# A change to a kernel

A Trainium2 kernel in raw Bass. Each change is traced through the code before it is run; then its result is given, and at the end why.

## The inputs

From the reference program:

~~~python
D_MODEL = 1024
BATCH = 1
SEQ = 2048
DEPTH = 1
DEC_BATCH = 8
DEC_SEQ = 1
PAST_LEN = 2048
PAGE_SIZE = 128
HEAD_DIM_A = 64
N_HEADS_A = D_MODEL // 128
N_KV_A = N_HEADS_A // 4
GROUP_A = N_HEADS_A // N_KV_A
WIDTH_A = N_HEADS_A * HEAD_DIM_A
WINDOW = 128
BLOCK_Q = 128
ROT_DIM = HEAD_DIM_A // 4
ROPE_THETA = 500000.0
HEAD_DIM_B = 128
N_HEADS_B = D_MODEL // 256
WIDTH_B = N_HEADS_B * HEAD_DIM_B
CHUNK_B = 64
EPS = 1e-6
PROJ_SIZES = [WIDTH_A, N_KV_A * HEAD_DIM_A, N_KV_A * HEAD_DIM_A, WIDTH_A,
              WIDTH_B, WIDTH_B, WIDTH_B, WIDTH_B]
D_IN = sum(PROJ_SIZES)
SPLIT_POINTS = [int(s) for s in np.cumsum(PROJ_SIZES)[:-1]]
kernel_name = 'hybrid_swa_sink_hgrn2_gated_merge_adaln_step'
_drawn_inputs = setup_inputs
def setup_inputs(seed: int = 0) -> dict:
    key = jax.random.key(seed)
    ks = jax.random.split(key, 24)
    f32 = jnp.float32
    nrm = lambda k, shape, s: jax.random.normal(k, shape, f32) * s
    D = D_MODEL
    return {
        'x_prompt': nrm(ks[0], (BATCH, SEQ, D), 1.0),
        'x_sample': nrm(ks[1], (DEC_BATCH, DEC_SEQ, D), 1.0),
        'cache_win_k': nrm(ks[2], (DEPTH, DEC_BATCH, WINDOW, N_KV_A, HEAD_DIM_A), 1.0),
        'cache_win_v': nrm(ks[3], (DEPTH, DEC_BATCH, WINDOW, N_KV_A, HEAD_DIM_A), 1.0),
        'state_hgrn': nrm(ks[4], (DEPTH, DEC_BATCH, N_HEADS_B, HEAD_DIM_B, HEAD_DIM_B), 0.3),
        'c_prompt': nrm(ks[5], (BATCH, D), 1.0),
        'c_sample': nrm(ks[6], (DEC_BATCH, D), 1.0),
        'w_ada': nrm(ks[7], (DEPTH, D, 3 * D), 0.5 * D ** -0.5),
        'b_ada': nrm(ks[8], (DEPTH, 3 * D), 0.02),
        'norm_g': 1.0 + nrm(ks[9], (DEPTH, D), 0.05),
        'w_in': nrm(ks[10], (DEPTH, D, D_IN), D ** -0.5),
        'q_norm_g': 1.0 + nrm(ks[11], (DEPTH, HEAD_DIM_A), 0.05),
        'k_norm_g': 1.0 + nrm(ks[12], (DEPTH, HEAD_DIM_A), 0.05),
        'sinks': nrm(ks[13], (DEPTH, N_HEADS_A), 0.5),
        'lb_logits': nrm(ks[14], (DEPTH + 1, WIDTH_B), 0.5),
        'o_norm_g': 1.0 + nrm(ks[15], (DEPTH, HEAD_DIM_B), 0.05),
        'w_merge': nrm(ks[16], (DEPTH, D, 2 * D), D ** -0.5),
        'b_merge': nrm(ks[17], (DEPTH, 2 * D), 0.1),
        'w_proj_a': nrm(ks[18], (DEPTH, WIDTH_A, D), WIDTH_A ** -0.5),
        'w_proj_b': nrm(ks[19], (DEPTH, WIDTH_B, D), WIDTH_B ** -0.5),
        'w_out': nrm(ks[20], (DEPTH, D, D), D ** -0.5),
    }
def setup_inputs(seed=0):
    import zlib
    import numpy as np
    out = dict(_drawn_inputs(seed))
    spreads = {}
    factors = {'q_norm_g': 27.185, 'sinks': 200.0, 'o_norm_g': 5.297, 'b_merge': 6.126}
    for name, (base, spread) in spreads.items():
        noise = np.random.default_rng([zlib.crc32(name.encode()), seed]).standard_normal(out[name].shape)
        drawn = base * np.exp(spread * noise) if base else spread * noise
        out[name] = __import__('jax').numpy.asarray(drawn.astype(out[name].dtype))
    for name, factor in factors.items():
        out[name] = (out[name] * factor).astype(out[name].dtype)
    return out
~~~

## The kernel

This version passes the check below. Parts that the changes do not touch are left out, as marked.

~~~python
import numpy as np
import concourse.bass as bass
from concourse import mybir
from contextlib import ExitStack
F32, F32R, I32, U8 = mybir.dt.float32, mybir.dt.float32r, mybir.dt.int32, mybir.dt.uint8
ALU, ACT, AX = mybir.AluOpType, mybir.ActivationFunctionType, mybir.AxisListType
D, SEQ, NS = 1024, 2048, 8
TB, NIT = 512, 4
P, KT, NT = 128, D // 128, TB // 128
HB = 4
DH, G, M4 = 64, 2, 4
EPS = 1e-6
NEG = -1e30
C_QA, C_KA, C_VA, C_ZA, C_QB, C_FB, C_IB, C_ZB = 0, 512, 640, 768, 1280, 1792, 2304, 2816
V_ADA, V_NG, V_BM, V_LB0, V_LB1, V_OG, NV = 0, 24, 32, 48, 52, 56, 57
def _merges():
    out = [(c, j) for j in range(4) for c in ("ga", "gb")]
    for j in range(8):
        out += [("pa", j), ("pb", j)] + ([("ga", j + 2), ("gb", j + 2)] if 1 < j < 6 else [])
    return out
UNITS = ([("B", t) for t in range(NT)] + [("A", t) for t in range(NT)] + [("za", m) for m in range(4)]
         + [("f", h) for h in range(4)] + [("qb", h) for h in range(4)] + [("ib", t) for t in range(NT)] + [("zb", h) for h in range(4)]
         + _merges()
         + [(o, t) for o in ("o0", "o1") for t in range(NT)])
NU = len(UNITS)
UIX = {u: n for n, u in enumerate(UNITS)}
OUT_COLS = {"o0": (0, 4), "o1": (4, 4)}
BLOCKS = ([("q", 3), ("k", 0), ("v", 0)] + [("q", m) for m in range(3)] + [("za", m) for m in range(4)]
# ... lines 29 to 31 left out
NB = len(BLOCKS)
BIX = {u: n for n, u in enumerate(BLOCKS)}
NSLOT, NRAW = 6, 3
SLOT = [n % NSLOT for n in range(22)] + [4, 5, 2, 3]
SLOT[18:22] = [0, 1, 2, 3]
SLOT += [n % NSLOT for n in range(24)] + list(range(8))
def unit_blocks(u):
    kind, j = UNITS[u]
    if kind == "A":
        return [BIX[("q", m)] for m in range(3)]
    if kind == "B":
        return [BIX[("q", 3)], BIX[("k", 0)], BIX[("v", 0)]]
    if kind == "ib":
        return [BIX[("ib", h)] for h in range(4)]
    if kind in OUT_COLS:
        c, n = OUT_COLS[kind]
        return [BIX[("out", c + i)] for i in range(n)]
    return [BIX[("pa" if kind == "pb" else kind, j)]]
FIRST_UNIT, FINAL_UNIT = {}, {}
# ... lines 51 to 54 left out
GROUPS = {0: [["q3", "k0", "v0"], ["q0", "q1", "q2"], ["za0", "za1", "za2", "za3"], ["f0", "f1", "f2", "f3"],
# ... lines 56 to 60 left out
GROUPS = {it: [[BIX[(n[:-1], int(n[-1]))] for n in g] for g in gs] for it, gs in GROUPS.items()}
EARLY = {BIX[n]: v for n, v in {("q", 3): .5, ("k", 0): .5, ("v", 0): 1, ("q", 0): 2, ("q", 1): 2.5,
                                ("q", 2): 3}.items()}
OUT_AT = (56.5, 57.5, 58, 59.5, 60.5, 61, 61.5, 62.5)
SPOT, HOLDER, ATTACH, BURST_AT = [], [], {}, {}
COST = {"A": 3, "B": 3, "pa": 2, "pb": 2}
BEGIN = [0]
# ... lines 68 to 97 left out
SIDE, USES, BANK, PARTS = {}, {b: [] for b in ("XA", "XB", "XC", "XD")}, {}, {}
def put(it, u, hf, task, a, bank=None, key=None):
    SIDE.setdefault((it, u, hf), []).append((task, a, bank, key or (it, task, a)))
# ... lines 101 to 103 left out
SAMPLE_SLOT = {}
S_AT, PV_AT = (18, 20, 22, 25, 27, 30, 32, 35), (24, 29, 34, 38)
BAND = 160
def at_half(it, n, *rest):
    put(it, n // 2, n % 2, *rest)
put(0, 0, 0, "xturn", 2)
put(0, 0, 1, "xturn", 3)
for it in range(NIT):
# ... lines 112 to 117 left out
    if it < 2:
        for _n, _g in enumerate(GROUPS[it]):
            for _b in _g:
                _s = BURST_AT[it * NB + _b] - it * NU
# ... lines 122 to 124 left out
    for _t in range(NT):
        put(it, 2 + _t, 0, "qtB", _t, "XB" if _t % 2 else "XA")
        put(it, 6 + _t, 0, "qtA", _t, "XB" if _t % 2 else "XA")
    put(it, 3, 1, "rsk", 0)
    put(it, 5, 1, "kt", 0, "XA")
    put(it, 7, 1, "rsq", 0)
    for _n in range(8):
        at_half(it, S_AT[_n], "S", _n, "XA")
        at_half(it, S_AT[_n] + 1, "norm", _n)
    for _t in range(NT):
        at_half(it, PV_AT[_t], "PVa", _t, "XA")
        at_half(it, PV_AT[_t], "PV", _t, "XB")
        if _t < 3:
            at_half(it, PV_AT[_t], "turn", 2 * _t + 2)
    if it == 0:
        put(0, 20, 0, "dg", 3, "XA", (0, "dg", 0))
    else:
        for _h in range(HB):
            at_half(it, (35, 38, 38, 40)[_h], "dg", _h, "XC", (it, "dg", 0))
    for _l in range(7):
        at_half(it, 42 + 2 * _l, "level", _l, "XA" if _l % 2 else "XB")
    for _t in range(NT):
        put(it, 28 + _t, 0, "KT", _t, "XC")
        put(it, 28 + _t, 1, "o", _t, "XB")
        put(it, 28 + _t, 1, "st", _t, "XA")
    put(it, 32, 0, "onorm", 0)
    for _t in range(NT):
        at_half(it, 67 + _t, "yT", _t, "XB" if _t % 2 else "XA")
    if it < NIT - 1:
        for _n, _t in enumerate((2, 3, 0, 1)):
            put(it, (40, 41, 46, 47)[_n], 1, "xst", _t)
        put(it, 50, 1, "rstd", 0)
        for _t in range(NT):
            put(it, (55, 56, 62, 63)[_t], 1, "sx_", _t)
            put(it, (60, 61, 63, 64)[_t], 1, "xT", _t, "XB" if _t % 2 else "XA")
            put(it, (61, 62, 64, 65)[_t], 0, "hh", _t)
    if it == 0:
# ... lines 162 to 169 left out
    if it == 1:
# ... lines 171 to 175 left out
        for _n in range(6):
            _s = SAMPLE_SLOT[(1, _n)] + 1
            put(1, int(_s), int(2 * _s) % 2, "sx", _n, "XC")
            if _n >= 4:
                _s += 1 + (_n == 4)
                put(1, int(_s), int(2 * _s) % 2, "sOT", _n - 4, "XC")
for it in range(NIT):
    for u in range(NU):
        for hf in (0, 1):
            for _task, _a, _bank, _key in SIDE.get((it, u, hf), []):
                if _bank:
                    if _key not in BANK:
                        BANK[_key] = _bank
                        USES[_bank].append(_key)
                    PARTS.setdefault(_key, []).append((_task, _a))
USE = {key: n for b in USES for n, key in enumerate(USES[b])}
AFTER_SCORES = {UIX[("f", 0)]: (UIX[("f", 0)], 1), UIX[("f", 1)]: (UIX[("f", 1)], 1), UIX[("f", 3)]: (UIX[("f", 3)] + 1, 0)}
SUMMED = {a: n + 1 for n, a in enumerate((2, 3, 6, 7, 8, 9, 10))}
TH = {(c, j): j for c in ("za", "f", "zb") for j in range(4)}
TH.update({(c, j): (4, 6, 0, 2, 0, 2, 0, 2)[j] + (c == "gb") for j in range(8) for c in ("ga", "gb")})
TH_PREV, _last = {}, {}
for _it in range(NIT):
    for _u in UNITS:
        if _u in TH:
            if TH[_u] in _last:
                TH_PREV[(_it,) + _u] = _last[TH[_u]]
            _last[TH[_u]] = (_it,) + _u
SEMS = (["D0_full", "D1_full", "D0_free", "D1_free"] + [f"X{c}_{w}" for c in "ABCD" for w in ("full", "free")]
        + [f"w_in{n}" for n in range(NRAW)] + ["w_hi", "w_lo", "burst", "th_full", "kk", "sq", "ssq", "qa", "k_sc",
           "lvl", "dgp", "at0", "smax", "p_exp", "p_norm", "kst", "on", "yf", "yh", "yl", "y7f", "y7h", "y7l", "x_in0", "x_in1", "xst", "rstd",
           "xn", "h_hi", "h_lo", "grow", "s_rows", "s_th", "s_sq8", "s_sc", "s_exp", "s_p", "ckv", "s_oT",
           "s_f", "s_ib", "esel", "s_sq", "s_yb", "s_y", "s_o", "s_o1", "s_win", "s_st_out", "xsr"]
        + ["vr"] + [f"xr{t}" for t in range(NT)] + [f"out{t}" for t in range(NT)] + [f"s_st{b}" for b in range(NS)]
        + [f"ada{k}" for k in range(2 * KT)] + [f"gw{p}" for p in range(4)]
        + ["p_late", "p_load0", "p_load1", "p_load2", "p_load3", "p_load4", "p_c", "p_T", "p_xs", "p_mod", "hm", "p_vec", "p_lb", "p_exp0", "p_rows", "p_scale", "p_x2",
           "p_x3", "p_bg", "fin", "act_step", "dve_step", "pool_step"])
def h_tiles(it, t):
    return 8 + 4 * it + t + 1 if it >= 0 else 2 * t + 2
class Eng:
    def __init__(self, eng, own, sems):
        self.e, self.own, self.sems = eng, own, sems
        self.n, self.seen, self.at = {}, {}, None
    def wait_ge(self, name, n):
        if n > self.seen.get(name, 0):
            self.e.wait_ge(self.sems[name], n)
            self.seen[name] = n
    def done(self, ins, name=None, at=None, by=1):
        name = name or self.own
        self.n[name] = self.n.get(name, 0) + by
        ins.then_inc(self.sems[name], by)
        self.at = (name, at or self.n[name])
    def settle(self):
        self.wait_ge(*self.at)
    def unit_full(self, it, u):
        self.wait_ge(f"D{u % 2}_full", (it * NU + u) // 2 + 1)
    def unit_left(self, it, kind, j):
        u = UIX[(kind, j)]
        self.wait_ge(f"D{u % 2}_free", (it * NU + u) // 2 + 1)
    def leave(self, ins, it, u):
        self.done(ins, f"D{u % 2}_free", (it * NU + u) // 2 + 1)
    def full(self, *key):
        self.wait_ge(f"{BANK[key]}_full", USE[key] + 1)
    def freed(self, *key):
        self.wait_ge(f"{BANK[key]}_free", USE[key] + 1)
    def free(self, ins, *key):
        self.done(ins, f"{BANK[key]}_free", USE[key] + 1)
def build(nc, A, O):
    ctx = ExitStack()
    with ctx:
        def sb(name, shape, dt=F32):
            return ctx.enter_context(nc.sbuf_tensor(name, shape, dt))
# ... lines 247 to 255 left out
        shift, gscale = sb("shift", [P, KT, 9]), sb("gscale", [P, KT, 9])
        gate_bc, gate_s = sb("gate_bc", [P, D]), sb("gate_s", [P, KT, NS])
        bm_half = sb("bm_half", [P, 16])
        lbt = sb("lbt", [P, 6, HB])
# ... lines 260 to 269 left out
        for n in ("hi", "lo"):
            first = ExitStack()
            first.enter_context(nc.sbuf_tensor(f"six_{n}", [P, NSLOT * KT * P], F32))
            half = first.enter_context(nc.sbuf_tensor(f"s_st_{n}", [P, NS // 2, HB * P], F32))
# ... lines 274 to 276 left out
            wide_w.append(sb(f"w_{n}_t", [P, NSLOT + 2, KT, P], F32R))
        st_a, w_hi, st_b, w_lo = wide_w
        ya_hi, ya_lo = (w[:, NSLOT:].rearrange("p s k c -> p (s k c)").rearrange("p (m n) -> p m n", m=4) for w in (w_hi, w_lo))
        R1 = sb("x_or_AT", [P, 2048])
        x_t = R1[:, :].rearrange("p (s n) -> p s n", s=2)
        AT = R1[:, :].rearrange("p (h n) -> p h n", h=HB)
# ... lines 283 to 286 left out
        PT = R23[:, M4 * BAND:3 * M4 * BAND].rearrange("p (g m k) -> p g m k", g=G, m=M4)
# ... lines 288 to 291 left out
        qa, q3 = (yf[:, :, c:c + w].rearrange("p s (n d) -> p s n d", d=DH) for c, w in ((0, 384), (384, 128)))
        acc = sb("acc_t", [P, TB])
        kst = sb("kst_t", [P, HB, P])
        hS, yS = sb("hS_or_yS", [P, KT, 32]), sb("cT_or_ab", [P, KT, 32])
        srow = sb("srow", [P, TB])
        first = ExitStack()
        rowsS = first.enter_context(nc.sbuf_tensor("rowsS", [8, 1280], F32))
# ... lines 299 to 310 left out
        sza = first.enter_context(nc.sbuf_tensor("silu_za", [P, 4, TB], F32))
        ibtok = first.enter_context(nc.sbuf_tensor("ibtok", [P, NT, HB * P], F32))
# ... lines 313 to 315 left out
        xr = first.enter_context(nc.sbuf_tensor("xr", [P, NT, D], F32))
# ... lines 317 to 319 left out
        qq = first.enter_context(nc.sbuf_tensor("qq", [P, HB, TB], F32))
        ff = first.enter_context(nc.sbuf_tensor("ff", [P, HB, TB], F32))
        kk = first.enter_context(nc.sbuf_tensor("kk", [P, HB, TB], F32))
        qT = first.enter_context(nc.sbuf_tensor("qT_or_szb", [P, M4, TB], F32))
        first.close()
        szb = qT
        y_hi, y_lo = sb("y_hi_t", [P, KT, TB], F32R), sb("y_lo_t", [P, KT, TB], F32R)
        def thx(kind, j):
            n = TH[(kind, j)]
            return th[:, n, :] if n < 4 else (R2, R3)[n // 2 - 2][:, TB * (n % 2):TB * (n % 2) + TB]
        def f32(ap):
            return ap.bitcast(F32)
        esel = sb("esel", [P, NS], F32R)
        sm = sb("sm", [P, 688])
        def small(n, start=[0]):
            a = sm[:, start[0]:start[0] + n]
            start[0] += n
            return a
# ... lines 338 to 346 left out
        def part(n, start=[0]):
            a = sS[:, start[0]:start[0] + n]
            start[0] += n
            return a
# ... lines 351 to 359 left out
        for b, w in (("D0", 512), ("D1", 512), ("XA", 1024), ("XB", 1024), ("XC", 512), ("XD", 512)):
            pb[b] = ctx.enter_context(nc.psum_tensor(f"ps_{b}", [P, w], F32))
        XA, XB, XC, XD = (pb[b] for b in ("XA", "XB", "XC", "XD"))
        S = {n: ctx.enter_context(nc.semaphore("s_" + n)) for n in SEMS}
        def flat(t, n):
            return t.rearrange("p h n -> p (h n)")[:, 0:n]
# ... lines 366 to 377 left out
        def block_dmas(n):
# ... lines 379 to 392 left out
            src, c0 = ((w_in, base[kind] + P * j) if kind in base else
                       (w_out, P * j) if kind == "out" else (w_merge, P * j + (D if kind == "gb" else 0)))
            return [(dst, src[:, c0:c0 + P].rearrange("(k p) c -> p k c", p=P))]
        came, _c = [], [0] * NRAW
        for n in range(NIT * NB):
            _c[n % NRAW] += 16 * len(block_dmas(n))
            came.append(_c[n % NRAW])
        bursts = {}
        for it in (0, 1):
# ... lines 402 to 407 left out
        def _(sp):
            s = Eng(sp, "none", S)
            def load(dst, src, name, **kw):
                s.done(sp.dma_start(dst, src, **kw), name, by=16)
            load(ident[:, :], A["c_ident"], "p_load0")
            load(misc[:, :], A["c_misc"], "p_load0")
            load(R2[0:8, :], A["c_sample"], "p_load0")
            load(R2[8:9, :], A["c_prompt"], "p_load0")
            def ada_load(k, h):
                load(ada[k].rearrange("p (s h n) -> p s h n", s=2, h=2)[:, :, h],
                     A["w_ada"][0, P * k:P * k + P, 0:2 * D].rearrange("p (s h n) -> p s h n", s=2, h=2)[:, :, h], f"ada{KT * h + k}")
            for t in range(NT):
                load(x_p[t], x[P * t:P * t + P, :], ("x_in0", "x_in1", "p_x2", "p_x3")[t])
            load(xs_row, xs, "p_load1")
            for r0, r1, n in ((V_ADA, V_NG, "b_ada"), (V_NG, V_BM, "norm_g"), (V_BM, V_LB0, "b_merge"),
                              (V_LB0, V_OG, "lb_logits")):
                load(vrow[r0:r1], A[n].rearrange("a (r c) -> (a r) c", c=P), "p_load1")
            load(vrow[V_OG:NV], A["o_norm_g"], "p_load1")
            for k in range(KT):
                ada_load(k, 0)
            def weights(n):
                if n >= NRAW:
                    s.wait_ge("w_lo", n - NRAW + 1)
                    if n - NRAW in bursts:
                        s.wait_ge(*bursts[n - NRAW])
                for dst, src in block_dmas(n):
                    load(dst, src, f"w_in{n % NRAW}")
            def x_tile(it, t):
                load(x_t[:, t % 2], x[(it + 1) * TB + P * t:(it + 1) * TB + P * t + P, :], f"x_in{t % 2}")
            later = {}
            for it in range(NIT):
                b0 = it * NU
                if it < NIT - 1:
                    later.setdefault(b0 + 33, []).append(("xst", it, 0))
                    later.setdefault(b0 + 43, []).append(("x01", it, 0))
                    later.setdefault(b0 + 60, []).append(("x23", it, 2))
                    later.setdefault(b0 + 61, []).append(("x23", it, 3))
                later.setdefault(b0 + 5, []).append(("vr", it, 0))
                later.setdefault(b0 + 59, []).append(("xr", it, 0))
                for t in range(NT):
                    if it == NIT - 1:
                        later.setdefault(b0 + 60 + t, []).append(("out1", it, t))
                    later.setdefault(b0 + 64 + t, []).append(("out", it, t))
# ... lines 451 to 454 left out
            for b in range(NS):
                later.setdefault(NU + b + 2, []).append(("sso", 1, b))
            later.setdefault(NU + 57, []).append(("xsr", 1, 0))
            later.setdefault(2 * NU + 2, []).append(("ys", 1, 0))
            events = [(u, e) for u in sorted(later) for e in later[u]]
            def event(what, it, a):
                if what == "xst":
                    s.full(it, "o", 3)
                    x_tile(it, 2), x_tile(it, 3)
                elif what == "vr":
                    s.wait_ge("sq", 8 * it + NT)
                    if it == 0:
                        s.wait_ge("p_scale", 1)
                        s.full(0, "gm", 0)
                    for t in range(NT):
                        s.wait_ge(f"out{t}", 16 * it)
                    for j in (1, 2, 3):
                        n = P - 32 * j
                        load(vr[0:n, j - 1], vtok[32 * j:P, 0:NT, :], "vr")
                        load(vr[n:P, j - 1], vtok[0:32 * j, 1:NT + 1, :], "vr")
                elif what == "x01":
                    s.wait_ge("xst", 8 + 8 * it + 4)
                    x_tile(it, 0), x_tile(it, 1)
                elif what == "x23":
                    s.full(it, "xT", a - 2)
                    x_tile(it, a)
                elif what == "xr":
                    s.unit_full(it, 59)
                    for t in range(NT):
                        r0 = it * TB + P * t
                        load(xr[:, t, :], x[r0:r0 + P, :], f"xr{t}")
                elif what == "out":
                    s.wait_ge("s_o", 4 * it + a + 1)
                    r0 = it * TB + P * a
                    c0 = 512 if it == NIT - 1 else 0
                    load(O[0][0, r0:r0 + P, c0:D], xr[:, a, c0:D], f"out{a}")
                elif what == "out1":
                    s.wait_ge("s_o1", a + 1)
                    r0 = it * TB + P * a
                    load(O[0][0, r0:r0 + P, 0:512], xr[:, a, 0:512], f"out{a}")
                elif what == "win":
                    for n, src in ((5, A["cache_win_k"]), (6, A["cache_win_v"])):
                        load(O[n][0, :, 0:P - 1], src[0, :, 1:P], "fin")
                elif what == "ckv":
                    s.full(0, "PV", 3)
                    s.wait_ge("s_rows", 1)
                    s.unit_left(0, "pb", 1)
                    if a == 0:
                        for n, src in ((5, qkS[:, 512:640]), (6, vS)):
                            load(O[n][0, :, P - 1].rearrange("b g d -> b (g d)"), src, "s_win")
                    else:
                        s.full(0, "sO", 0)
                    for n, c in ((0, "cache_win_k"), (1, "cache_win_v")):
                        load(ckv[:, n], A[c][0, 4 * a:4 * a + 4].rearrange("b p g d -> p b (g d)"), "ckv")
                    s.wait_ge("s_win", 32)
                    s.wait_ge("ckv", 64 * a + 32)
                    for n in range(2):
                        load(ckv[0:1, n], O[5 + n][0, 4 * a:4 * a + 4, P - 1:P].rearrange("b p g d -> p b (g d)"), "ckv")
                elif what == "sst":
                    s.unit_full(0, NU - 1)
                    for b in range(NS):
                        load(s_st[b].rearrange("p (h v) -> p h v", h=HB),
                             A["state_hgrn"][0, b].rearrange("h k v -> k h v"), f"s_st{b}")
                elif what == "sso":
                    s.freed(1, "vB", a)
                    load(O[7][0, a].rearrange("h k v -> k h v"), s_st[a].rearrange("p (h v) -> p h v", h=HB),
                         "s_st_out")
                elif what == "xsr":
                    s.wait_ge("s_yb", 1)
                    s.wait_ge("s_win", 32)
                    load(rowsS[:, 0:D], xs, "xsr")
                elif what == "ys":
                    s.freed(1, "sOT", 1)
# ... lines 528 to 532 left out
            load(ones[:, :], A["c_ones"], "p_load2")
            load(eye32[:, :], A["c_eye32"], "p_load2")
            load(lm_in, A["c_lmask"], "p_load2")
            load(rope[:, :, :], A["c_rope"].rearrange("p (t n) -> p t n", n=24), "p_load3")
            for n in range(4):
                load(gain4[:, n, :], A["q_norm_g" if n < 2 else "k_norm_g"].broadcast_to([P, DH]), "p_load3")
            for p in range(4):
                s.wait_ge("p_mod", (5, 6, 7, 7)[p])
                load(gate_w[p], A["w_ada"][0, 2 * P * p:2 * P * p + 2 * P, 2 * D:3 * D].rearrange(
                    "(k p) n -> p k n", p=P), f"gw{p}")
            load(amask[:, :, :], A["c_amask"].rearrange("p (a n) -> p a n", a=2), "p_load4")
            load(sink_b[:, :], A["sinks"].broadcast_to([P, 8]), "p_load4")
            load(sink_s[:, :], A["sinks"].rearrange("a h -> h a"), "p_load4", allow_slow_non_contiguous=True)
            s.full(-1, "xT", 1)
            load(bg, A["b_ada"][:, 2 * D:3 * D].broadcast_to([P, D]), "p_bg")
            for n in range(NRAW, NIT * NB):
                while events and events[0][0] <= max(SPOT[n - NRAW], BURST_AT.get(n - NRAW, 0)):
                    event(*events.pop(0)[1])
                weights(n)
            for _, e in events:
                event(*e)
            s.wait_ge("k_sc", NIT)
            s.freed(NIT - 1, "st", 3)
            for n, src in ((2, kbuf[:, 3, :]), (3, vtok[:, NT, :])):
                load(O[n][0, 0].rearrange("p g d -> p (g d)"), src, "fin")
            load(O[4][0, 0].rearrange("h k v -> k h v"), state[:, :, :], "fin")
            for t in range(NT):
                s.wait_ge(f"out{t}", 16 * NIT + 16)
            s.wait_ge("s_win", 32)
            s.wait_ge("s_st_out", 16 * NS)
            s.wait_ge("fin", 16 * 6)
        @blk.tensor
        def _(pe):
            mm, tr = nc.tensor.matmul, nc.tensor.transpose
            s = Eng(pe, "none", S)
            s.wait_ge("p_load0", 64)
            for k in range(KT):
                ins = tr(XA[:, 9 * k:9 * k + 9], R2[0:9, P * k:P * k + P], ident[0:9, 0:9])
            s.done(ins, "p_T")
            s.wait_ge("p_c", 1)
            def ada_half(h):
                for p in range(4):
                    for k in (2 * p, 2 * p + 1):
                        s.wait_ge(f"ada{KT * h + k}", 16)
                    for n, b in (((0, "D0"), (2, "XC")), ((1, "D1"), (3, "XD")))[h]:
                        for k in (2 * p, 2 * p + 1):
                            r = slice(32 * (k % 4), 32 * (k % 4) + 32)
                            ins = mm(pb[b][r, :], cT[:, k, :], ada[k][:, 512 * n:512 * n + 512], start=k < 4, stop=k >= 4)
                    s.done(ins, "p_mod")
            def turn_rows(h):
                bank, c = ((pb["D0"], 0), (XC, P))[h]
                for i in range(8):
                    n = 4 * h + i % 4 + 8 * (i // 4)
                    ins = mm(bank[:, c + 9 * i:c + 9 * i + 9], mod_rows[:, P * n:P * n + P], sel, start=True, stop=True)
                s.done(ins, "p_T")
            s.wait_ge("p_load1", 16 * 6)
            s.done(tr(XD[:, 0:NV], vrow, ident[0:NV, 0:NV]), "p_T")
            ada_half(0)
            def x_turn(it, t, src):
                key = (it, "xT", t)
                bank = pb[BANK[key]]
                s.wait_ge(f"{BANK[key]}_free", USE[key])
                s.wait_ge("xn", 4 * (it + 1) + t + 1)
                for k in range(KT):
                    ins = tr(bank[:, P * k:P * k + P], src[:, P * k:P * k + P], ident[:, :])
                s.done(ins, f"{BANK[key]}_full")
            x_turn(-1, 0, x_p[0]), x_turn(-1, 1, x_p[1])
            s.wait_ge("p_rows", 2)
# ... lines 601 to 604 left out
            s.wait_ge("p_vec", 1)
            ada_half(1)
            s.wait_ge("p_rows", 4)
            turn_rows(1)
            def dense(it, u, hf_):
                kind, j = UNITS[u]
                blocks = unit_blocks(u)
                bank = pb[f"D{u % 2}"]
                s0, nb = SLOT[blocks[0]], len(blocks)
                if hf_ == 0:
                    s.wait_ge(f"D{u % 2}_free", (it * NU + u) // 2)
                    s.wait_ge("w_lo", it * NB + blocks[-1] + 1)
                    if it and u < NT:
                        s.wait_ge("h_lo", h_tiles(it - 1, u))
                    if (kind, j) == ("pa", 0):
                        s.wait_ge("yl", 16 * it + 4)
                    if (kind, j) == ("pb", 0):
                        s.wait_ge("yl", 16 * it + 8)
                hi, lo, k0, nk = h_hi, h_lo, 0, KT
                if kind == "pa":
                    hi, lo, nk = ya_hi, ya_lo, 4
                elif kind == "pb":
                    hi, lo, k0, nk = yb_hi, yb_lo, 4, 4
                elif kind in OUT_COLS:
                    hi, lo = y_hi, y_lo
                if it == 0 and u < NT:
                    s.wait_ge("h_lo", (1, 3, 2, 4, 5, 6, 7, 8)[2 * u + hf_])
                for k in range(hf_ * nk // 2, (hf_ + 1) * nk // 2):
                    if u == 60:
                        s.wait_ge(*(("yl", 16 * it + 9 + k) if k < 7 else ("y7l", it + 1)))
                    if u == 61:
                        s.wait_ge("yl", 16 * it + 16)
                    for r, (w, a) in enumerate(((w_hi, hi), (w_hi, lo), (w_lo, hi))):
                        go, end = (k == 0 and r == 0), (k == nk - 1 and r == 2)
                        if kind in ("A", "B", "ib", *OUT_COLS):
                            ins = mm(bank[:, 0:P * nb].rearrange("p (n c) -> p n c", c=P), a[:, k, P * j:P * j + P],
                                     w[:, s0:s0 + nb, k, :], start=go, stop=end)
                        else:
                            ins = mm(bank[:, :], w[:, s0, k0 + k, :], a[:, k, :], start=go, stop=end)
                if hf_:
                    s.done(ins, f"D{u % 2}_full")
            def side(it, task, a, key):
                if task == "xT":
                    x_turn(it, a, x_t[:, a % 2])
                    return
                if task == "xturn":
                    x_turn(-1, a, x_p[a])
                    return
                if key not in USE:
                    return
                b = BANK[key]
                bank = pb[b]
                if PARTS[key][0] == (task, a):
                    s.wait_ge(f"{b}_free", USE[key])
                if task == "PVa":
                    return
                if task == "gm":
                    for p in range(4):
                        s.wait_ge(f"gw{p}", 16)
                        for n in range(2):
                            for k in (2 * p, 2 * p + 1):
                                r = slice(32 * (k % 4), 32 * (k % 4) + 32)
                                ins = mm(bank[r, 512 * n:512 * n + 512], cT[:, k, :],
                                         gate_w[p][:, k % 2, 512 * n:512 * n + 512], start=k < 4, stop=k >= 4)
                elif task == "gb":
                    s.wait_ge("grow", 1)
                    s.wait_ge("p_late", 1)
                    for n in range(2):
                        ins = mm(bank[:, 512 * n:512 * n + 512], selbc, grow[:, 512 * n:512 * n + 512],
                                 start=True, stop=True)
                elif task == "gS":
                    for k in range(KT):
                        ins = mm(bank[:, NS * k:NS * k + NS], grow[:, P * k:P * k + P], sel[:, 0:NS],
                                 start=True, stop=True)
                elif task == "bu":
# ... lines 680 to 685 left out
                    if kind == "pa":
                        s.wait_ge("s_yb", 1)
                        s.freed(0, "sO", 1)
                        for h in range(2):
                            for k in range(4):
                                ins = mm(bank[32 * k:32 * k + 32, P * (2 * c + h):P * (2 * c + h) + P],
                                         yS[:, 4 * h + k, :], raw[:, 4 * h + k, :], start=True, stop=True)
                    else:
                        if kind == "out":
                            s.wait_ge("s_y", 4)
                        for k in range(KT):
                            ins = mm(bank[32 * (k % 4):32 * (k % 4) + 32, P * c:P * c + P], hS[:, k, :], raw[:, k, :],
                                     start=k < 4, stop=k >= 4)
                    if PARTS[key][-1] != (task, a):
                        s.done(ins, "burst")
                        return
                elif task in ("sx", "sy"):
                    s.freed(it, "sg", a)
                    nb = len(GROUPS[it][a]) * (2 if it and a < 4 else 1)
                    if task == "sy":
                        ins = mm(bank[0:8, 0:P * nb], sel[:, 0:NS], srow[:, 0:P * nb], start=True, stop=True)
                    else:
                        for c in range(nb):
# ... lines 709 to 717 left out
                elif task == "sS":
                    s.freed(0, "sQ", 0)
                    s.freed(0, "sT", a)
                    for b_ in range(4):
                        ins = mm(bank[0:8, P * b_:P * b_ + P], qz[:, 4 * a + b_], kTs[:, b_, :], start=True, stop=True)
                elif task == "sP":
                    s.wait_ge("s_p", a + 1)
# ... lines 725 to 732 left out
                elif task == "vB":
                    s.wait_ge("s_ib", 1)
                    ins = mm(bank[:, :], esel[64:104, a:a + 1].broadcast_to([40, P]), ib2, start=True, stop=True)
                elif task == "so":
                    s.freed(1, "vB", a)
                    s.wait_ge("esel", 1)
                    for h in range(HB):
                        ins = mm(bank[32 * h:32 * h + 32, 0:P], qz_b[:, h, a, :], s_st[a][:, P * h:P * h + P],
                                 start=a == 0, stop=a == NS - 1)
                elif task == "soss":
                    s.wait_ge("s_sq", 1)
                    ins = tr(bank[:, 0:P], srow[:, 0:P], ident[:, :])
                elif task == "sOT":
# ... lines 746 to 841 left out
        def _(act):
            fn = nc.scalar.activation
            s = Eng(act, "act_step", S)
            def split_hi(n):
                s.wait_ge(f"w_in{n % NRAW}", came[n])
                if HOLDER[n] >= 0:
                    s.unit_full(*divmod(HOLDER[n], NU))
                s.done(fn(w_hi[:, SLOT[n % NB]], w_raw[:, n % NRAW], ACT.Copy), "w_hi")
            def squares(src, t, junk):
                for c in range(2):
                    s.wait_ge("xst", s.n.get("xst", 0))
                    s.done(fn(junk, src[:, 512 * c:512 * c + 512], ACT.Square,
                              accum_out=xst[:, 2 * t + c:2 * t + c + 1]), "xst")
            def scale_x(it, t, src):
                s.wait_ge("rstd", it + 2)
                s.done(fn(src, src, ACT.Copy, scale=rst[:, t:t + 1]), "xn")
            def h_high(it, t):
                if it >= 0 and t == 0:
                    s.unit_full(it, UIX[("gb", 7)])
                s.freed(it, "xT", t)
                s.done(fn(h_hi[:, :, P * t:P * t + P], hf[t % 2], ACT.Copy), "h_hi")
            def h_high_half(t, q):
                s.freed(-1, "xT", t) if q else s.wait_ge("hm", t + 1)
                k = slice(4 * q, 4 * q + 4)
                s.done(fn(h_hi[:, k, P * t:P * t + P], hf[t % 2][:, k], ACT.Copy), "h_hi")
# ... lines 867 to 886 left out
            def evac(it, u):
# ... lines 888 to 918 left out
                elif kind in ("A", "B"):
# ... lines 920 to 927 left out
                    s.done(ins, "sq")
            def high(dst, n):
                s.done(fn(dst, yf[:, n % 2, :] if dst.shape[-1] == TB else
                          yf[:, n % 2, :].rearrange("p (m n) -> p m n", m=4), ACT.Copy), "yh", n + 1)
# ... lines 932 to 1007 left out
            for it in range(NIT):
                for u in range(NU):
                    for hf_ in (0, 1):
# ... lines 1011 to 1019 left out
                        for task, a, _, key in SIDE.get((it, u, hf_), []):
                            side(it, task, a, key)
                            if task == "PV":
                                s.freed(it, "PV", a)
                                if it == 1 and a == 0:
                                    s.wait_ge("s_st_out", 16 * NS)
                                high(ya_hi[:, :, P * a:P * a + P], 16 * it + a)
                            if task == "PV" and a == 3:
# ... lines 1028 to 1038 left out
        def _(dve):
# ... lines 1040 to 1042 left out
            def do(ins, name=None):
                s.done(ins, name)
                s.settle()
            def leave(ins, it, u):
                s.leave(ins, it, u)
                s.settle()
            def free(ins, *key):
                s.free(ins, *key)
                s.settle()
            def bear():
                v.memset(idle[:, :], 0.0)
            def rsqrt(out, a, t, u):
                do(ts(t.bitcast(I32), a.bitcast(I32), 1, None, ALU.logical_shift_right))
                do(ts(out.bitcast(I32), t.bitcast(I32), -1.0, float(0x5F3759DF), ALU.mult, ALU.add))
                for _ in range(3):
                    do(tt(t, out, out, ALU.mult))
                    do(tt(u, t, a, ALU.mult))
                    do(ts(t, u, -0.5, 1.5, ALU.mult, ALU.add))
                    do(tt(out, out, t, ALU.mult))
            def rotate(q, row, n):
                x16 = q[:, :, 0:16].rearrange("p n (c d) -> p n c d", c=2)
                np_ = q.shape[0]
                r1, r2 = rt1[0:np_, 0:n], rt2[0:np_, 0:n]
                row = row[0:np_]
                s.done(tt(r1, x16, row[:, 0:8].unsqueeze(1).unsqueeze(1).broadcast_to([np_, n, 2, 8]), ALU.mult))
                for c in range(2):
                    s.done(tt(r2[:, :, c, :], x16[:, :, 1 - c, :],
                              row[:, 8 + 8 * c:16 + 8 * c].unsqueeze(1).broadcast_to([np_, n, 8]), ALU.mult))
                s.settle()
                return tt(x16, r1, r2, ALU.add)
            def wide(c0, n):
                return vec[:, c0:c0 + KT].unsqueeze(2).broadcast_to([P, KT, n])
            def row_scales(it):
                s.wait_ge("xst", 8 * (it + 2))
                do(tt(xw3, xst[:, 0:8:2], xst[:, 1:8:2], ALU.add))
                do(ts(xw3, xw3, 1.0 / D, EPS, ALU.mult, ALU.add))
                rsqrt(rst, xw3, xw1, xw2)
                do(ts(rst, rst, 1.0, None, ALU.mult), "rstd")
            def modulate(it, t):
                s.full(it, "xT", t)
                s.wait_ge("h_lo", h_tiles(it, t - 2) if t >= 2 else h_tiles(it - 1, t + 2))
                bank = pb[BANK[(it, "xT", t)]]
                for k in range(KT):
                    ins = ts(hf[t % 2][:, k, :], bank[:, P * k:P * k + P], gscale[:, k, 8:9], shift[:, k, 8:9],
                             ALU.mult, ALU.add)
                free(ins, it, "xT", t)
            def modulate_half(t, q):
                s.full(-1, "xT", t)
                if t >= 2:
                    s.wait_ge("h_lo", t + 1)
                bank = pb[BANK[(-1, "xT", t)]]
                for k in range(4 * q, 4 * q + 4):
                    ins = ts(hf[t % 2][:, k, :], bank[:, P * k:P * k + P], gscale[:, k, 8:9], shift[:, k, 8:9],
                             ALU.mult, ALU.add)
                free(ins, -1, "xT", t) if q else do(ins, "hm")
            def modulation(h):
                s.wait_ge("p_T", 3 + h)
                k = slice(4 * h, 4 * h + 4)
                bank, c = ((pb["D0"], 0), (XC, P))[h]
                rows = [bank[:, c + 36 * n:c + 36 * n + 36].rearrange("p (k b) -> p k b", b=9) for n in (0, 1)]
                b_sh, b_sc, g_n = (vec[:, c0 + 4 * h:c0 + 4 * h + 4].unsqueeze(2).broadcast_to([P, 4, 9])
                                   for c0 in (V_ADA, V_ADA + KT, V_NG))
                s.done(tt(shift[:, k, :], rows[0], b_sh, ALU.add))
                do(tt(gscale[:, k, :], rows[1], b_sc, ALU.add))
                do(stt(gscale[:, k, :], gscale[:, k, :], 1.0, g_n, ALU.add, ALU.mult))
# ... lines 1108 to 1158 left out
            s.done(cp(lmask[:, :, :].rearrange("p l n -> p (l n)"), lm_in))
            s.done(cp(esel[64:96, :], ident[64:96, 64:72]))
            s.done(cp(esel[96:104, :], ident[96:104, 96:104]))
            s.done(ts(ib2[0:32].rearrange("p (n c) -> p n c", c=P), ident[64:96].unsqueeze(1).broadcast_to([32, 4, P]),
                      0.0, None, ALU.mult))
            s.wait_ge("p_load3", 16 * 5)
            def evac(it, u):
# ... lines 1166 to 1182 left out
                elif kind == "B":
# ... lines 1184 to 1187 left out
                    elif j == 0:
                        s.wait_ge("yl", 16 * it)
                    if it and j == 0:
                        s.full(it - 1, "kt", 0)
                    q, k = q3[:, j % 2], kbuf[:, j, :].rearrange("p (n d) -> p n d", d=DH)
# ... lines 1193 to 1199 left out
                elif kind in ("za", "zb"):
                    s.wait_ge("th_full", 8 * it + j + 4 * (kind == "zb") + 1)
                    if kind == "za":
                        for t in range(NT):
                            s.wait_ge(f"out{t}", 16 * it)
                    elif j == 0:
                        s.full(it, "S", 7)
                    leave(stt((sza if kind == "za" else szb)[:, j, :], thx(kind, j), 1.0, bank[:, :], ALU.add, ALU.mult),
                          it, u)
                elif kind == "pa":
                    s.unit_left(it, "ga", j)
                    s.unit_full(it, u)
                    leave(stt(acc[:, :], thx("ga", j), 1.0, bank[:, :], ALU.add, ALU.mult), it, u)
                elif kind == "pb":
                    n = 16 * it + 8 + j
                    s.unit_left(it, "gb", j)
                    s.unit_full(it, u)
                    s.wait_ge("yl", n - 1)
                    y, a, b = yf[:, n % 2, :], slice(0, P), slice(P, TB)
                    if j == 7:
                        do(stt(y[:, a], thx("gb", j)[:, a], 1.0, bank[:, a], ALU.add, ALU.mult))
                        s.done(tt(y[:, a], y[:, a], acc[:, a], ALU.add), "y7f")
                        leave(stt(y[:, b], thx("gb", j)[:, b], 1.0, bank[:, b], ALU.add, ALU.mult), it, u)
                        do(tt(y[:, b], y[:, b], acc[:, b], ALU.add), "yf")
                    else:
                        leave(stt(y, thx("gb", j), 1.0, bank[:, :], ALU.add, ALU.mult), it, u)
                        do(tt(y, y, acc[:, :], ALU.add), "yf")
                elif kind in OUT_COLS:
                    c0, w = P * OUT_COLS[kind][0], P * OUT_COLS[kind][1]
                    s.unit_full(it, u)
                    leave(tt(acc[:, 0:w], bank[:, 0:w], gate_bc[:, c0:c0 + w], ALU.mult), it, u)
                    s.wait_ge(f"xr{j}", 16 * (it + 1))
                    do(tt(xr[:, j, c0:c0 + w], xr[:, j, c0:c0 + w], acc[:, 0:w], ALU.add), "s_o" if kind == "o1" else "s_o1" if it == NIT - 1 else None)
            def column_sums(it, a, key, dst=None):
                s.full(*key)
                if dst is None:
                    n = SUMMED[a]
                    if n > 2:
                        s.wait_ge("s_th", n - 2)
                    dst = red[:, n % 2]
                if it and a == 0:
                    s.wait_ge("s_th", SUMMED[10])
                ins = v.tensor_reduce(dst, bank_of(key)[:, 0:TB].rearrange("p (c g b) -> p c b g", g=4, b=32)[:, :, 0:NS, :],
                                      AX.X, ALU.add)
                free(ins, *key)
            def bank_of(key):
                return pb[BANK[key]]
            def blocks(a, w):
                r = a[:, :, 0:TB].rearrange("p h (n c r) -> p h n c r", c=2, r=w)
                return r[:, :, :, 0, :], r[:, :, :, 1, :]
            def yf_slot(n):
                s.wait_ge("yl", n - 1)
                return yf[:, n % 2, :].rearrange("p (m n) -> p m n", m=4)
            def side(it, task, a, key):
                if key in USE:
# ... lines 1255 to 1259 left out
                elif task == "gb":
                    s.full(*key)
                    free(stt(gate_bc[:, :], XB[:, :], 0.5, bg, ALU.mult, ALU.add), *key)
                elif task == "gS":
                    s.full(*key)
# ... lines 1265 to 1267 left out
                elif task == "dg":
# ... lines 1269 to 1272 left out
                    s.full(*key)
                    h = slice(3 if it else 0, 4)
                    do(tt(qq[:, h, :], qq[:, h, :], ff[:, h, :], ALU.mult), "lvl")
                    free(tt(AT32, bank[:, 0:512].rearrange("p (n i) -> p n i", i=32),
                            eye32[:, :].unsqueeze(1).broadcast_to([P, 16, 32]), ALU.mult), *key)
                elif task == "level":
# ... lines 1279 to 1295 left out
                    if a == 4:
                        s.wait_ge("at0", it + 1)
                        for g in range(4):
                            r = slice(32 * g, 32 * g + 32)
                            s.done(cp(at[r, :, r], AT32[r]))
                        s.settle()
                    elif a == 5:
                        for g in (0, 2):
                            r, c = slice(32 * g, 32 * g + 32), 32 * g + 32
                            s.done(cp(at[r, 0:16:2, c:c + 32], bank[r, 0:256].rearrange("p (n i) -> p n i", i=32)))
                            ins = cp(at[r, 1:16:2, c:c + 32], bank[c:c + 32, 0:256].rearrange("p (n i) -> p n i", i=32))
# ... lines 1307 to 1310 left out
                elif task in ("rsk", "rsq"):
                    r = slice(6, 10) if task == "rsk" else slice(0, 6)
                    q, w, t1, t2 = (v_[:, :, r] for v_ in (rq_t, rqa_t, rqt_t, rqu_t))
                    do(ts(w, q, 1.0 / DH, EPS, ALU.mult, ALU.add))
                    rsqrt(q, w, t1, t2)
                    r = slice(6, 8) if task == "rsk" else r
                    s.done(ts(rq_t[:, :, r], rq_t[:, :, r], DH ** -0.5, None, ALU.mult))
                    if task == "rsk":
# ... lines 1319 to 1460 left out
                elif task == "vB":
                    s.full(*key)
                    s.wait_ge("s_f", a + 1)
                    for h in range(HB):
                        o = s_st[a][:, P * h:P * h + P]
# ... lines 1466 to 1490 left out
                elif task == "sOT":
                    s.full(*key)
                    s.wait_ge("xsr", 16)
                    r = rowsS[:, 512 * a:512 * a + 512]
                    free(tt(r, bank[0:8, :], r, ALU.add), *key)
            for it in range(NIT):
                for u in range(NU):
                    if (it, u) == (1, 0):
                        s.wait_ge("h_lo", h_tiles(0, 3))
                        s.wait_ge("s_win", 32)
                        do(cp(ib_hi, ibS))
                        s.done(cp(rowsR[64:72, 0:512], ibS))
# ... lines 1503 to 1519 left out
        def _(pool):
            g_ = nc.gpsimd
            s = Eng(pool, "pool_step", S)
            def split_lo(n):
                s.wait_ge("w_hi", n + 1)
                c = SLOT[n % NB]
                for k in range(0, KT, 2):
                    ins = g_.tensor_tensor(w_lo[:, c, k:k + 2], w_raw[:, n % NRAW, k:k + 2], f32(w_hi[:, c, k:k + 2]),
                                           ALU.subtract)
                s.done(ins, "w_lo")
            def h_low(it, t):
                s.wait_ge("h_hi", h_tiles(it, t))
                c = slice(P * t, P * t + P)
                for k in range(0, KT, 2):
                    ins = g_.tensor_tensor(h_lo[:, k:k + 2, c], hf[t % 2][:, k:k + 2], f32(h_hi[:, k:k + 2, c]), ALU.subtract)
                s.done(ins, "h_lo")
            def low(dst, hi, n):
                s.wait_ge("yh", n + 1)
                src = yf[:, n % 2, :]
                if dst.shape[-1] != TB:
                    src = src.rearrange("p (m n) -> p m n", m=4)
                s.done(g_.tensor_tensor(dst, src, f32(hi), ALU.subtract), "yl", n + 1)
# ... lines 1542 to 1581 left out
                                s.done(g_.tensor_tensor(o, o, fS[:, :, a:a + 1].broadcast_to([P, HB, P]), ALU.mult), "s_f")
# ... lines 1583 to 1613 left out
OUTS = [(1, SEQ, D), (NS, 1, D), (1, 1, P, G, DH), (1, 1, P, G, DH), (1, 1, HB, P, P),
        (1, NS, P, G, DH), (1, NS, P, G, DH), (1, NS, HB, P, P)]
INS = ["x_prompt", "x_sample", "cache_win_k", "cache_win_v", "state_hgrn", "c_prompt", "c_sample", "w_ada",
       "b_ada", "norm_g", "w_in", "q_norm_g", "k_norm_g", "sinks", "lb_logits", "o_norm_g", "w_merge",
       "b_merge", "w_proj_a", "w_proj_b", "w_out"]
def kernel(**inputs):
    import concourse.bacc as bacc
    from concourse.bass_utils import run_bass_kernel_spmd
    nc = bacc.Bacc("TRN2", target_bir_lowering=False, num_devices=1, dynamic_dma_scratch_size=1024)
    arrays = {n: np.ascontiguousarray(inputs[n]) for n in INS}
    arrays.update(constants())
    aps = {n: nc.dram_tensor(f"in_{n}", a.shape, mybir.dt.from_np(a.dtype), kind="ExternalInput").ap()
           for n, a in arrays.items()}
    outs = [nc.dram_tensor(f"out_{n}_dram", s, F32, kind="ExternalOutput").ap() for n, s in enumerate(OUTS)]
    build(nc, aps, outs)
    r = run_bass_kernel_spmd(nc, [{f"in_{n}": a for n, a in arrays.items()}], core_ids=[0])
    return tuple(r.results[0][f"out_{n}_dram"] for n in range(len(OUTS)))
~~~

## The check

Each version is built for the chip and then run in the instruction-level simulator with its race detector on. The run must end, and the outputs must be finite and agree with the reference within bounds. A version can fail by a data race, a semaphore race, a deadlock, NaN or inf, wrong values, a read of memory that it has not written, or a refusal by the build. The simulator fills memory that was never written with NaN and refuses most reads of bytes that still belong to an earlier tile. The race detector takes semaphore waits and drains, with what follows from them, as order. Queue order serves between TensorE's matmuls and transposes, except in the row-tile case below; on another engine it does not order a compute instruction's write after an earlier compute instruction's read, whatever the distance. It also counts as data races, when nothing orders them, two engines on one PSUM bank and 32-partition quadrant, reads included; two matmuls from different row tiles of one tiling mode into one bank and quadrant; and two Pool instructions in which different Q7 cores both read or both write the same 16 partitions, the cores being counted from each operand's start partition. A wait on an engine's compute instruction covers its earlier compute instructions. Most reads of SBUF or PSUM bytes last written under another tensor's name are refused, padding included.

## Change 1, to the kernel above

~~~diff
--- before.py
+++ after.py
@@ -204,7 +204,7 @@
         + [f"w_in{n}" for n in range(NRAW)] + ["w_hi", "w_lo", "burst", "th_full", "kk", "sq", "ssq", "qa", "k_sc",
            "lvl", "dgp", "at0", "smax", "p_exp", "p_norm", "kst", "on", "yf", "yh", "yl", "y7f", "y7h", "y7l", "x_in0", "x_in1", "xst", "rstd",
            "xn", "h_hi", "h_lo", "grow", "s_rows", "s_th", "s_sq8", "s_sc", "s_exp", "s_p", "ckv", "s_oT",
-           "s_f", "s_ib", "esel", "s_sq", "s_yb", "s_y", "s_o", "s_o1", "s_win", "s_st_out", "xsr"]
+           "s_f", "s_ib", "esel", "s_sq", "s_yb", "s_y", "s_o", "s_o1", "tail", "s_win", "s_st_out", "xsr"]
         + ["vr"] + [f"xr{t}" for t in range(NT)] + [f"out{t}" for t in range(NT)] + [f"s_st{b}" for b in range(NS)]
         + [f"ada{k}" for k in range(2 * KT)] + [f"gw{p}" for p in range(4)]
         + ["p_late", "p_load0", "p_load1", "p_load2", "p_load3", "p_load4", "p_c", "p_T", "p_xs", "p_mod", "hm", "p_vec", "p_lb", "p_exp0", "p_rows", "p_scale", "p_x2",
@@ -484,10 +484,12 @@
                         r0 = it * TB + P * t
                         load(xr[:, t, :], x[r0:r0 + P, :], f"xr{t}")
                 elif what == "out":
-                    s.wait_ge("s_o", 4 * it + a + 1)
                     r0 = it * TB + P * a
                     c0 = 512 if it == NIT - 1 else 0
-                    load(O[0][0, r0:r0 + P, c0:D], xr[:, a, c0:D], f"out{a}")
+                    for h in range(2 if (it, a) == (NIT - 1, NT - 1) else 1):
+                        s.wait_ge("s_o", 4 * it + a + 1 + h)
+                        c = slice(c0, D) if (it, a) != (NIT - 1, NT - 1) else slice(512 + 256 * h, 768 + 256 * h)
+                        load(O[0][0, r0:r0 + P, c], xr[:, a, c], f"out{a}")
                 elif what == "out1":
                     s.wait_ge("s_o1", a + 1)
                     r0 = it * TB + P * a
@@ -557,7 +559,7 @@
                 load(O[n][0, 0].rearrange("p g d -> p (g d)"), src, "fin")
             load(O[4][0, 0].rearrange("h k v -> k h v"), state[:, :, :], "fin")
             for t in range(NT):
-                s.wait_ge(f"out{t}", 16 * NIT + 16)
+                s.wait_ge(f"out{t}", 16 * NIT + 16 + 16 * (t == NT - 1))
             s.wait_ge("s_win", 32)
             s.wait_ge("s_st_out", 16 * NS)
             s.wait_ge("fin", 16 * 6)
@@ -629,6 +631,16 @@
                     hi, lo = y_hi, y_lo
                 if it == 0 and u < NT:
                     s.wait_ge("h_lo", (1, 3, 2, 4, 5, 6, 7, 8)[2 * u + hf_])
+                if (it, u) == (NIT - 1, NU - 1):
+                    if hf_:
+                        s.wait_ge("XA_free", len(USES["XA"]))
+                    for k in range(KT):
+                        for r, (w, a) in enumerate(((w_hi, y_hi), (w_hi, y_lo), (w_lo, y_hi))):
+                            dst = (bank, XA)[hf_]
+                            ins = mm(dst[:, 0:256].rearrange("p (n c) -> p n c", c=P), a[:, k, P * j:P * j + P],
+                                     w[:, s0 + 2 * hf_:s0 + 2 * hf_ + 2, k, :], start=k == 0 and r == 0, stop=k == KT - 1 and r == 2)
+                    s.done(ins, f"D{u % 2}_full" if hf_ else "tail")
+                    return
                 for k in range(hf_ * nk // 2, (hf_ + 1) * nk // 2):
                     if u == 60:
                         s.wait_ge(*(("yl", 16 * it + 9 + k) if k < 7 else ("y7l", it + 1)))
@@ -1224,6 +1236,13 @@
                     else:
                         leave(stt(y, thx("gb", j), 1.0, bank[:, :], ALU.add, ALU.mult), it, u)
                         do(tt(y, y, acc[:, :], ALU.add), "yf")
+                elif (it, u) == (NIT - 1, NU - 1):
+                    for h in range(2):
+                        s.unit_full(it, u) if h else s.wait_ge("tail", 1)
+                        s.wait_ge(f"xr{j}", 16 * (it + 1))
+                        c = slice(512 + 256 * h, 768 + 256 * h)
+                        do(tt(acc[:, 256 * h:256 * h + 256], (bank, XA)[h][:, 0:256], gate_bc[:, c], ALU.mult))
+                        do(tt(xr[:, j, c], xr[:, j, c], acc[:, 256 * h:256 * h + 256], ALU.add), "s_o")
                 elif kind in OUT_COLS:
                     c0, w = P * OUT_COLS[kind][0], P * OUT_COLS[kind][1]
                     s.unit_full(it, u)
~~~

### Trace

1. Hunks in order.
   - SEMS gains "tail".
   - SP event "out": for (it, a) = (3, 3), two DMAs of 256 columns, each behind its own s_o value.
   - SP end: out3 is awaited 16 higher.
   - PE dense: for (3, 67), half 0 writes D1[0:256] and signals tail; half 1 writes XA[0:256] after an XA_free wait and signals D1_full.
   - DVE evac: for (3, 67), two passes over acc, gate_bc, xr and s_o; the D1_free increment goes away.

2. Which unit is it? UNITS has 7 groups of 4 = 28. `_merges()` gives 8 + 16 + 8 = 32 (j = 2..5 adds two each), and the output units add 8, so NU = 68. Unit 67 is ("o1", 3), with j = 3 and 67 % 2 = 1, hence D1. OUT_COLS["o1"] = (4, 4), blocks out4..out7. SLOT ends with `list(range(8))`, so these are slots 4..7 and s0 = 4. Half 0 takes w[:, 4:6] and half 1 w[:, 6:8]; the tensors have NSLOT + 2 = 8 slots, so both are in bounds. Columns 512..767 and 768..1023 result, in step with the DVE slices `512 + 256 * h`.

3. New semaphore: does the count stay legal? Adding SEMS by line: 12 for D and X, 3 w_in, then 9, 18, 12, 12 (with tail), 17 for vr/xr/out/s_st, 20 for ada/gw, 23 for the rest: 126. The Trainium skill's architecture overview gives 256 hardware semaphores per core; some of them are reserved. There is one increment of tail and one wait for 1, so no other increment can meet that wait.

4. SP counts. s_o normally gets one increment per o1 tile: after it = 0..2 it is 12. In it = 3, tiles 0, 1, 2 give 13, 14, 15; tile 3 gives 16 and 17. SP waits 4·3 + 3 + 1 + h = 16, then 17. For a = 0 the wait is 13 and the slice is (512, 1024); for it = 1, a = 2 it is 7 with (0, 1024). These match the old values.

5. out3 total: it = 0, 1, 2 give 48; in it = 3, out1 gives 16 and the two halves 32, so 96. The final wait is 64 + 16 + 16 = 96. For t < 3, 48 + 16 + 16 = 80, as waited. Could an intermediate wait be met by the wrong DMA? Waits on `out{t}` are 16·it, at most 48, in vr, za and ACT's ib evac of it = 3. The out1 DMA of it = 3 waits for s_o1, which DVE raises in o0 units, after its za waits and, through PE's D0_free and D1_free waits, after ACT's ib waits, and SP issues vr at b0 + 5, before out1. Thus no increment beyond 48 can reach those waits.

6. PE half 0. The new block stands after the `hf_ == 0` waits: D1_free ≥ 271 // 2 = 135 (unit 65 evacuated) and w_lo for the last block. The removed in-loop waits concern u = 60 and 61 only; PE waited yl = 64 at u = 61, and w_lo of out7 covers the in-order lower splits. Half 0 now uses k = 4..7 of y already, whose readiness those earlier waits gave. Start is only at k = 0, r = 0; stop at k = 7, r = 2; 24 matmuls form one group. Out [128, 2, 128] matches moving [128, 2, 128] in float32r, 256 columns within one 2 KiB bank.

7. PE half 1 into XA: is anybody still on that bank? XA is [P, 1024] float32, two banks; columns 0..255 lie in its first. `USES["XA"]` lists each key once, and its use n is released by a free that counts n + 1. In it = 3 the xT puts are absent (`if it < NIT - 1`); the last XA puts printed are yT 0 and 2, at halves 67 and 69, that is u = 33 and 34. The wait for len(USES["XA"]) needs every key's free, including the last.

8. Can that last free be missing, making a hang? The yT consumer is left out. In it = 0..2 a later XA use, xT, waits for a count that includes yT 2, so the consumer frees it there; nothing printed makes the free depend on the iteration. It happens long before unit 67 in the program order of its engine, and needs no result of unit 67. Closed as far as the printed lines go. The prologue's transposes into XA that signal p_T carry no free and are not in USES through a key, so they do not shift the count.

9. PSUM collisions. While PE writes XA, DVE reads D1[0:256]; these are different banks, and the skill's PSUM page reports collisions per bank and quadrant only. The D1 read follows tail, attached to the last D1 matmul. The XA read follows `unit_full`: D1_full ≥ 136, attached to the last XA matmul; PE matmuls complete in order. D1_full still gets exactly one increment from unit 67, so its count is unchanged.

10. DVE branch. It sits after `pb` and before `OUT_COLS`, so unit 67 takes it. Pass 0 waits tail 1 and xr3 = 64, multiplies D1[0:256] by gate_bc[:, 512:768] into acc[:, 0:256], settles, and adds into xr[:, 3, 512:768], settles. Pass 1 uses acc[:, 256:512] and XA. Each do() waits its own completion, which covers the reuse of acc after unit 66 and the acc read. One PSUM input per instruction, the other in SBUF, all starting at partition 0: legal.

11. xr against DMA: the h = 0 store reads columns 512..767 while DVE adds into 768..1023, and out1 reads 0..511. All disjoint; each store follows the s_o value of its own columns.

12. The dropped leave: who would wait D1_free = 136? Dense waits at most 135, for unit 67 itself. `unit_left` serves pb, ga, gb and similar kinds, not o1. ACT's evac is partly left out; a wait there on the final D1_free has no printed trace, nor does evac's unprinted head decide anything: even an early unit_full there would only delay DVE, since PE's second half does not need DVE's first.

13. Weighing. Slots, counters, banks and store slices agree for the first, middle and last trips. The riskiest new access is PE's write of XA in half 1; `s.wait_ge("XA_free", len(USES["XA"]))` orders it after every earlier reader. The residual risk is an unseen line about the final yT free. The forecast is a pass.

Verdict before the run: it passes the check (chance of passing: 92 in 100).

### Result

The version passed the check. It also gave the right result on a Trainium2 chip.

## Why change 1 passed

A near version failed with a data race:

~~~text
PsumBankConflict: PSUM bank conflict (core 0): DVE READ(ps_D1) and the earlier PE WRITE(ps_D1) both use PSUM bank 1, partitions 0-31, and nothing orders them: the earlier instruction is PE instruction #9894 and engine DVE is only synchronized with PE instructions through #9875.
Prior Instruction I-11809 :  PE Matmult out=[dt.float32@ps_D1_set+256:[[512, 128], [1, 256]]] in=[dt.float32r@w_hi_t_set+6912:[[8192, 128], [1024, 2], [1, 128]], dt.float32r@y_hi_t_set+3456:[[4096, 128], [1, 128]]] start_tensor_calc=False stop_tensor_calc=False tile_size=(128, 128) tile_position=(0, 0) 
[cut]
~~~

From that version to this one:

~~~diff
--- before.py
+++ after.py
@@ -633,7 +633,10 @@
                     s.wait_ge("h_lo", (1, 3, 2, 4, 5, 6, 7, 8)[2 * u + hf_])
                 if (it, u) == (NIT - 1, NU - 1):
+                    if hf_:
+                        s.wait_ge("XA_free", len(USES["XA"]))
                     for k in range(KT):
                         for r, (w, a) in enumerate(((w_hi, y_hi), (w_hi, y_lo), (w_lo, y_hi))):
-                            ins = mm(bank[:, 256 * hf_:256 * hf_ + 256].rearrange("p (n c) -> p n c", c=P), a[:, k, P * j:P * j + P],
+                            dst = (bank, XA)[hf_]
+                            ins = mm(dst[:, 0:256].rearrange("p (n c) -> p n c", c=P), a[:, k, P * j:P * j + P],
                                      w[:, s0 + 2 * hf_:s0 + 2 * hf_ + 2, k, :], start=k == 0 and r == 0, stop=k == KT - 1 and r == 2)
                     s.done(ins, f"D{u % 2}_full" if hf_ else "tail")
@@ -1239,5 +1242,5 @@
                         s.wait_ge(f"xr{j}", 16 * (it + 1))
                         c = slice(512 + 256 * h, 768 + 256 * h)
-                        do(tt(acc[:, 256 * h:256 * h + 256], bank[:, 256 * h:256 * h + 256], gate_bc[:, c], ALU.mult))
+                        do(tt(acc[:, 256 * h:256 * h + 256], (bank, XA)[h][:, 0:256], gate_bc[:, c], ALU.mult))
                         do(tt(xr[:, j, c], xr[:, j, c], acc[:, 256 * h:256 * h + 256], ALU.add), "s_o")
                 elif kind in OUT_COLS:
~~~

The change lets DVE empty the first 256 columns of the last output tile while PE still computes the other 256. The easiest place to break was the bank for that second half.

The near version kept both halves in D1: half 1 wrote `bank[:, 256 * hf_:256 * hf_ + 256]`. Its message names a DVE READ(ps_D1) and PE #9894, a write at `ps_D1_set+256`, both in PSUM bank 1, partitions 0-31, with DVE synchronized only through #9875. Offsets 6912 and 3456 decode to slot 6, k = 6, j = 3 with `w_hi` and `y_hi`. That is the 19th matmul of half 1, so #9875 fits the half 0 matmul that signals `tail`. The read is likely the first pass's multiply. Disjoint columns do not help: the check counts bank and quadrant, and the skill's PSUM page reports real collisions at disjoint columns too.

`dst = (bank, XA)[hf_]` keeps the bank DVE reads apart from the one PE writes; `(bank, XA)[h][:, 0:256]` reads the matching place, pass 1 behind `unit_full`. Borrowing XA adds a duty to its earlier readers, met by `s.wait_ge("XA_free", len(USES["XA"]))`. A version without that wait: not run.

The trace in hindsight. The forecast was right. Step 9 decided it: PE writes XA while DVE reads D1, and collisions go by bank and quadrant. Step 7 closed the borrowed bank with the full `XA_free` count. Recounted: NU = 68, 126 semaphores, `D1_free` 135, `D1_full` 136, `s_o` 16 and 17, `out3` 96.

Step 8 rested on left-out lines, the consumer of yT 2; step 12 on the unprinted parts of both evac functions. The completed run settles that the last XA free arrives and that nothing hangs on the dropped `D1_free` increment. Step 13 ranked PE's write of XA as the riskiest new access; the near run shows the shared D1 bank was a trap as well.

To carry over. When a matmul output is split so that another engine can read the first part early, check that the part still being written lies in another PSUM bank (or quadrant), and that a borrowed bank waits for all its earlier readers.
